# A change to a kernel

A Trainium2 kernel in raw Bass. Each change is traced through the code before it is run; then its result is given, and at the end why.

## The inputs

From the reference program:

~~~python
D_MODEL = 1024
BATCH = 1
SEQ = 256
DEPTH = 2
D_CONV = 256
CONV_WIDTH = 3
D_SSM = 256
SSM_GROUP = 16
N_SSM_GROUPS = D_SSM // SSM_GROUP
SSM_STATE = 64
DT_MIN = 1e-3
DT_MAX = 1e-1
N_Q_HEADS = 8
N_KV_HEADS = 2
HEAD_DIM = 64
D_ATTN = N_Q_HEADS * HEAD_DIM
D_KV = N_KV_HEADS * HEAD_DIM
WINDOW = 128
BLOCK = 128
N_BRANCH = 3
D_FF = 2816
ALPHA = (2 * DEPTH) ** 0.25
BETA = (8 * DEPTH) ** -0.25
LN_EPS = 1e-5
D_IN = 3 * D_CONV + D_SSM + D_ATTN + 2 * D_KV + N_BRANCH * D_MODEL
kernel_name = 'hybrid_gated_conv_s5_swa_macaron_deepnorm'
~~~

The reference program's inputs, by name, type and shape:

~~~text
x: float32 [1, 256, 1024]
ffn1_w_gate: float32 [2, 1024, 2816]
ffn1_w_up: float32 [2, 1024, 2816]
ffn1_w_down: float32 [2, 2816, 1024]
ln1_g: float32 [2, 1024]
ln1_b: float32 [2, 1024]
w_in: float32 [2, 1024, 4864]
conv_w: float32 [2, 3, 256]
conv_b: float32 [2, 256]
ssm_a_re: float32 [2, 16, 64]
ssm_a_im: float32 [2, 16, 64]
ssm_log_dt: float32 [2, 16]
ssm_b_re: float32 [2, 16, 64, 16]
ssm_b_im: float32 [2, 16, 64, 16]
ssm_c_re: float32 [2, 16, 16, 64]
ssm_c_im: float32 [2, 16, 16, 64]
ssm_d: float32 [2, 256]
ssm_w_glu: float32 [2, 256, 256]
attn_sinks: float32 [2, 8]
w_br_conv: float32 [2, 256, 1024]
w_br_ssm: float32 [2, 256, 1024]
w_br_attn: float32 [2, 512, 1024]
w_out: float32 [2, 1024, 1024]
ln2_g: float32 [2, 1024]
ln2_b: float32 [2, 1024]
ffn2_w_gate: float32 [2, 1024, 2816]
ffn2_w_up: float32 [2, 1024, 2816]
ffn2_w_down: float32 [2, 2816, 1024]
ln3_g: float32 [2, 1024]
ln3_b: float32 [2, 1024]
~~~

## The kernel

This version passes the check below. Parts that the changes do not touch are left out, as marked.

~~~python
import math
from contextlib import ExitStack
import concourse.bass as bass
from concourse import mybir
F32 = mybir.dt.float32
F32R = mybir.dt.float32r
BF16 = mybir.dt.bfloat16
ALU = mybir.AluOpType
ACT = mybir.ActivationFunctionType
AX = mybir.AxisListType
P = 128
DEPTH, D, SEQ, DFF = 2, 1024, 256, 2816
KC = D // P
NT = SEQ // P
ALPHA = (2 * DEPTH) ** 0.25
EPS = 1e-5
UPPER_FIRST = (4, 5, 6, 7, 0, 1, 2, 3)
PAIRS = ((4, 5), (6, 7), (0, 1), (2, 3))
SLOTS = 3
CHUNK = 2048
STEPS = DFF // 256
FFN_CHUNKS = 3 * STEPS
PROJ_CHUNKS = 19
MIX_CHUNKS = PROJ_CHUNKS + 8
LAYER_CHUNKS = 2 * FFN_CHUNKS + MIX_CHUNKS
MIX0 = FFN_CHUNKS
# ... lines 27 to 32 stand in the diff
OFF_B, OFF_C, OFF_H, OFF_U, OFF_Q, OFF_K, OFF_G = 0, 256, 512, 768, 1024, 1536, 1792
HD, HEADS = 64, 8
STATE_TILES = 8
MASKED = -3.0e38
# ... lines 37 to 45 left out
for _k in (QA, QB):
    DMAS[MIX0 + _k] = 4
for _k in ATTN + CONV_SSM + (KV, GS):
    DMAS[MIX0 + _k] = 2
LANDED = [16 * sum(DMAS[_j] for _j in range(_k % SLOTS, _k + 1, SLOTS)) for _k in range(LAYER_CHUNKS)]
LANDED_LAYER = [16 * sum(DMAS[_s::SLOTS]) for _s in range(SLOTS)]
N_LN = 96
ROW_ARE, ROW_AIM, ROW_DT, ROW_CW, ROW_CB, ROW_D, N_SMALL = 0, 16, 32, 48, 60, 64, 68
class Events:
    def __init__(self, sem, layer, before=0, unit=1):
        self.sem, self.layer, self.before, self.unit = sem, layer, before, unit
    def at(self, l, n):
        return l * (self.layer * self.unit) + (n + self.before) * self.unit
# ... lines 59 to 64 left out
def trunk(nc, x, ffn1_w_gate, ffn1_w_up, ffn1_w_down, ln1_g, ln1_b, w_in, conv_w, conv_b,
# ... lines 66 to 69 left out
    with ctx:
# ... lines 71 to 80 left out
        w_hi = [sb(f"w_hi{s}", [P, CHUNK], F32R) for s in range(SLOTS)]
        w_lo = [sb(f"w_lo{s}", [P, CHUNK], F32R) for s in range(SLOTS)]
        xT = sb("xT", [P, KC, 2, SEQ], F32R)
# ... lines 84 to 99 left out
        qT, cv_c, cv_h = overlay([("qT", [P, 4, SEQ], F32)], [("cv_c", [P, 2, SEQ], F32), ("cv_h", [P, 2, SEQ], F32)])
# ... lines 101 to 120 left out
        zero_b, uT = overlay([("zero_b", [P, 512], BF16)], [("uT", [P, 2, SEQ], F32)])
# ... lines 122 to 141 left out
        ps = ctx.enter_context(nc.psum_tensor("ps", [P, 8, 512], F32))
        hid_dram = nc.dram_tensor("hid_dram", (4, 32, 4, P), F32, kind="Internal").ap()
        acc = ps[:, 0:4, :].rearrange("p (t h) n -> p t h n", t=NT)
        def sem(name):
            return ctx.enter_context(nc.semaphore(name))
# ... lines 147 to 152 left out
        landed = [sem(f"landed{s}") for s in range(SLOTS)]
# ... lines 154 to 162 left out
        lo_made = Events(sem("lo_made"), LAYER_CHUNKS, before=SLOTS)
        used = Events(sem("used"), LAYER_CHUNKS, before=SLOTS)
# ... lines 165 to 192 left out
        bblk_made = Events(sem("bblk_made"), 1)
        bcT_done = Events(sem("bcT_done"), 1)
        bcT_made = Events(sem("bcT_made"), 1)
        rot_made = Events(sem("rot_made"), 1)
# ... lines 197 to 202 stand in the diff
        exp_made = Events(sem("exp_made"), 1)
        rden_made = Events(sem("rden_made"), 1)
        probs_made = Events(sem("probs_made"), 2)
# ... lines 206 to 229 left out
        sum_made = Events(sem("sum_made"), 2)
        sT_done = Events(sem("sT_done"), 4)
        sum_hi = Events(sem("sum_hi"), 4)
        sum_lo = Events(sem("sum_lo"), 4)
        carried = sem("carried")
        dve_chain, pool_chain = sem("dve_chain"), sem("pool_chain")
        def cols(slot):
            return slot[:, :].rearrange("p (c n) -> p c n", c=KC)
        def wide(slot):
            return slot[:, :].rearrange("p (c n) -> p c n", c=2)
        def paired(slot):
            return slot[:, :].rearrange("p (c n) -> p c n", c=4)
        block = ctx.enter_context(nc.Block())
        @block.sync
        def _(sp):
            first = [w[0].rearrange("(c p) n -> p c n", p=P) for w in (ffn1_w_gate, ffn1_w_up)]
            def first_columns_of(c0, n, slot):
                for i in range(2):
                    yield (paired(raw[slot])[:, c0 % 4:c0 % 4 + n, i * 256:i * 256 + 256], first[i][:, c0:c0 + n, 0:256])
# ... lines 249 to 251 left out
            for dst, src in first_columns_of(4, 2, 0):
                sp.dma_start(dst, src).then_inc(first_landed, 16)
            load_upper(1)
            sp.sem_inc(lo_made.sem, SLOTS)
            sp.sem_inc(used.sem, SLOTS)
            def load(l, k, parts, slot=None):
                slot = k % SLOTS if slot is None else slot
                sp.wait_ge(lo_made.sem, lo_made.at(l, k - SLOTS + 1))
                sp.sem_inc(carried, 1)
                for dst, src in parts(raw[slot]):
                    sp.dma_start(dst, src).then_inc(landed[slot], 16)
            def at_layer(w, l):
                return w[bass.ds(l, 1)].rearrange("a r n -> (a r) n")
            def columns(w, l, c0):
                return lambda r: [(cols(r), at_layer(w, l).rearrange("(c p) n -> p c n", p=P)[:, :, bass.ds(c0, 256)])]
            def gate_up(w_gate, w_up, l, upper, c0):
                def parts(r):
                    for n, w in enumerate((w_gate, w_up)):
# ... lines 270 to 274 left out
            def load_norm(l, g, b):
                for n, v in enumerate((g, b)):
# ... lines 277 to 285 left out
            def load_ffn(l, f, w_gate, w_up, w_down, small, after_steps, before_last):
                k0 = FFN0[f]
                if l == 0 and f == 0:
# ... lines 289 to 291 left out
                    for dst, src in first_columns_of(0, 2, 1):
                        sp.dma_start(dst, src).then_inc(second_landed, 16)
# ... lines 294 to 345 left out
            for l in range(DEPTH):
# ... lines 347 to 383 left out
                for p in range(GATE_PAIRS):
                    load(l, MIX0 + PAIR0 + 2 * p, gate_pair(l, p, 1))
                    load(l, MIX0 + PAIR0 + 2 * p + 1, gate_pair(l, p, 0))
# ... lines 387 to 412 left out
        def _(pe):
            mm = nc.tensor.matmul
            def take(l, k):
                pe.wait_ge(lo_made.sem, lo_made.at(l, k + 1))
            def project(slot, bank):
                h, w = cols(w_hi[slot]), cols(w_lo[slot])
                for m in range(2):
                    o = ps[:, bank, m * SEQ:m * SEQ + SEQ]
                    for i, c in enumerate(UPPER_FIRST):
                        n = slice(m * P, m * P + P)
                        mm(o, h[:, c, n], xT[:, c, 0, :], start=i == 0, stop=False)
# ... lines 424 to 429 stand in the diff
                mm(o, xT[:, c, 0, tok], w, start=False, stop=False, skip_group_check=True)
                return mm(o, xT[:, c, 1, tok], h, start=False, stop=c == UPPER_FIRST[-1], skip_group_check=True)
            def gate_up(hi, lo, t, c, bank):
                h, w = paired(hi)[:, c % 4, :], paired(lo)[:, c % 4, :]
                o, tok = ps[:, bank, :], slice(t * P, t * P + P)
                mm(o, xT[:, c, 0, tok], h, start=c == UPPER_FIRST[0], stop=False, skip_group_check=True)
                mm(o, xT[:, c, 0, tok], w, start=False, stop=False, skip_group_check=True)
                return mm(o, xT[:, c, 1, tok], h, start=False, stop=c == UPPER_FIRST[-1], skip_group_check=True)
            def first_gate_up(l, norm, t, p):
                pe.wait_ge(x_lo.sem, x_lo.at(l, 8 * norm + 4 * t + p + 1))
                hi, lo = (first_w_hi, first_w_lo) if p < 2 else (w_hi[0], w_lo[0])
                for c in PAIRS[p]:
                    last = gate_up(hi, lo, t, c, t)
                if t and p % 2:
                    last.then_inc(used.sem, 1)
            def accumulate(slot, buf, start=False, stop=False, tiles=range(NT), halves=((0, 1),), between=None):
                h, w = wide(w_hi[slot]), wide(w_lo[slot])
                for t in tiles:
                    for half in halves:
                        for c in range(2):
                            tok = slice(t * P, t * P + P)
                            for left, right, first in ((rows_hi, h, True), (rows_hi, w, False), (rows_lo, h, False)):
                                for n in half:
                                    last = mm(acc[:, t, n, :], left[:, buf, c, tok], right[:, c, n * 512:n * 512 + 512],
                                              start=start and first and c == 0,
                                              stop=stop and left is rows_lo and c == 1, skip_group_check=True)
# ... lines 456 to 460 left out
            def transposes(l, norm, t):
                b = 6 - 2 * t
                for c in UPPER_FIRST:
# ... lines 464 to 482 left out
            def gate_up_of_input():
# ... lines 484 to 517 left out
                last.then_inc(used.sem, 1)
# ... lines 519 to 526 left out
                last.then_inc(used.sem, 1)
            def third_of_input():
# ... lines 529 to 535 left out
                last.then_inc(used.sem, 1)
            def ffn(l, f, norm, turn):
# ... lines 538 to 542 left out
                def half(slot, upper):
# ... lines 544 to 548 left out
                    last.then_inc(used.sem, 1)
# ... lines 550 to 577 left out
                accumulate(1, 0, start=True).then_inc(used.sem, 1)
                with pe.Fori(2, STEPS - 1) as i:
                    step(i)
                    down(i)
                    accumulate(1, 0).then_inc(used.sem, 1)
# ... lines 583 to 587 left out
                take(l, k0 + FFN_CHUNKS - 1)
                pe.wait_ge(h_lo.sem, h_lo.at(l, s0 + STEPS))
                accumulate(2, 1, stop=True, tiles=(0,), halves=((0,), (1,))).then_inc(acc_done.sem, 1)
                accumulate(1, 0, tiles=(1,)).then_inc(used.sem, 1)
                pe.wait_ge(h_lo.sem, h_lo.at(l, s0 + STEPS + 1))
                accumulate(2, 1, stop=True, tiles=(1,), halves=((0,),), between=turn)
                accumulate(2, 1, stop=True, tiles=(1,), halves=((1,),)).then_inc(used.sem, 1)
            for l in range(DEPTH):
                ffn(l, 0, -1, lambda: transposes(l, 0, 0))
                def first_products(t, p):
                    pe.wait_ge(x_lo.sem, x_lo.at(l, 4 * t + p + 1))
                    hi, lo = (kv_w_hi, kv_w_lo) if p < 2 else (w_hi[0], w_lo[0])
                    for c in PAIRS[p]:
                        last = gate_up(hi, lo, t, c, t)
                    if t and p % 2:
                        last.then_inc(used.sem, 1)
                take(l, MIX0 + KV)
# ... lines 605 to 609 left out
                take(l, MIX0 + GS)
# ... lines 611 to 615 left out
                        n = (2 * u + ri) * P
                        nc.tensor.transpose(ps[:, 6, n:n + P], b_blk[:, ri, 4 * u:4 * u + 4, :], ident[:, :])
                        last = nc.tensor.transpose(ps[:, 7, n:n + P], c_in[:, u, ri, :, :], ident[:, :])
# ... lines 619 to 628 stand in the diff
                    pe.wait_ge(proj_read.sem, proj_read.at(l, GT - 1))
                    slot = (MIX0 + GT) % SLOTS
                    for t in range(NT):
                        for c in UPPER_FIRST:
                            last = by_token(t, c, w_hi[slot], w_lo[slot], ps[:, 4, t * SEQ:t * SEQ + SEQ])
                    last.then_inc(used.sem, 1)
                def gates_upper(p):
                    take(l, MIX0 + PAIR0 + 2 * p)
                    slot = (MIX0 + PAIR0 + 2 * p) % SLOTS
                    for t in range(NT):
                        pe.wait_ge(proj_read.sem, proj_read.at(l, PAIR0 + 2 * p - 1 + t))
                        for c in range(4, KC):
                            last = gate_up(w_hi[slot], w_lo[slot], t, c, 5 - t)
                    last.then_inc(used.sem, 1)
                def gates_lower(p):
                    take(l, MIX0 + PAIR0 + 2 * p + 1)
                    slot = (MIX0 + PAIR0 + 2 * p + 1) % SLOTS
                    for t in range(NT):
                        for c in range(4):
                            last = gate_up(w_hi[slot], w_lo[slot], t, c, 5 - t)
                        last.then_inc((used if t else tile_done).sem, 1)
                def input_states(g):
                    if g:
# ... lines 652 to 658 stand in the diff
                            last = mm(ps[:, (0, 1, 6, 7)[t], ri * SEQ:ri * SEQ + SEQ], bT[ch, g, ri, :], uT[ch, g, :],
                                      start=True, stop=True, tile_position=(ch.start, 0))
                    last.then_inc(bu_done.sem, 1)
                def output_states(g):
                    pe.wait_ge(x_state_made.sem, x_state_made.at(l, 2 * g + 2))
                    for ri in range(2):
                        for t in range(4):
                            ch = slice(32 * t, 32 * t + 32)
                            last = mm(ps[ch, 2, g * SEQ:g * SEQ + SEQ], cT[:, 4 * g + t, ri, :], sw[:, t // 2, ri, t % 2, :],
                                      start=ri == 0, stop=ri == 1, skip_group_check=True, tile_position=(0, ch.start))
                    last.then_inc(c_done.sem, 1)
                def transpose_probs(S, parts, g0):
                    for g in range(parts // 2):
                        banks = ((6, 7), (0, 1), (2, 3))[g0 + g]
                        for n in range(8):
                            i = 8 * g + n
                            src = S[:, i // 2, (i % 2) * P:(i % 2) * P + P] if parts == 4 else S[:, i, :]
                            for h, b in enumerate(banks):
# ... lines 677 to 680 left out
                def attend(blk):
                    pe.wait_ge(pT_made.sem, pT_made.at(l, 2 if blk else 3))
                    held = probsT if blk else probsT_first
                    for m in range(4):
                        terms = [(j, kb) for kb in range(blk + 1) for j in range(2)]
                        for j, kb in terms:
                            head = m + 4 * j
                            i = 2 * head + kb if blk else head
                            half = slice(HD * j, HD * j + HD)
# ... lines 690 to 704 stand in the diff
                    last = mm(ps[:, head // 2, (head % 2) * SEQ:(head % 2) * SEQ + SEQ],
                              qT[half, head % 4, P:2 * P], kz[half, head // 4, :], start=True, stop=True,
                              tile_position=(half.start, 0))
                last.then_inc(scores_done.sem, 1)
                for head, half in by_pairs:
                    last = mm(ps[:, 6 + head // 4, (head % 4) * P:(head % 4) * P + P],
                              qT[half, head % 4, 0:P], kz[half, head // 4, 0:P], start=True, stop=True,
                              tile_position=(half.start, 0))
                last.then_inc(scores_done.sem, 1)
                chunk(CC)
                pe.wait_ge(s_made.sem, s_made.at(l, 2))
                input_states(0)
                chunk(HH)
                chunk(BB)
# ... lines 719 to 743 left out
                for co in range(2):
                    for c in range(2):
                        last = mm(ps[:, 0, co * SEQ:co * SEQ + SEQ], w_glu[:, c, co * P:co * P + P], sw[:, 0, 0, c, :],
                                  start=c == 0, stop=c == 1)
                last.then_inc(glu_done.sem, 1)
                def branch(half, y, kc, yc, bank, slot):
                    h, w = paired(w_hi[slot]), paired(w_lo[slot])
                    for t in range(NT):
                        o, tok = ps[:, bank + t, :], slice(t * P, t * P + P)
                        for c in kc:
                            left = y[:, c - kc[0] + yc]
                            mm(o, left[:, 0, tok], h[:, c, :], start=c == kc[0], stop=False)
                            mm(o, left[:, 0, tok], w[:, c, :], start=False, stop=False)
                            last = mm(o, left[:, 1, tok], h[:, c, :], start=False, stop=c == kc[-1])
                    return last
                def attention(half):
                    take(l, MIX0 + ATTN[half])
# ... lines 761 to 765 left out
                    branch(half, y_attn, range(4), 0, 2, (MIX0 + ATTN[half]) % SLOTS).then_inc(used.sem, 1)
                def convolution(half):
                    take(l, MIX0 + CONV_SSM[half])
# ... lines 769 to 772 left out
                        pe.wait_ge(bu_made.sem, bu_made.at(l, 4))
                    branch(half, y_cs, range(2), 0, 6, (MIX0 + CONV_SSM[half]) % SLOTS).then_inc(conv_done.sem, 1)
                def states_out(half):
                    if half:
                        pe.wait_ge(br_read.sem, br_read.at(l, 3))
                    else:
                        pe.wait_ge(ys_lo.sem, ys_lo.at(l, 1))
                        pe.wait_ge(proj_read.sem, proj_read.at(l, PROJ_CHUNKS))
                    branch(half, y_cs, range(2, 4), 2, 4, (MIX0 + CONV_SSM[half]) % SLOTS).then_inc(used.sem, 1)
                def turn_sums(half):
                    pe.wait_ge(sum_made.sem, sum_made.at(l, half + 1))
                    for j in range(2):
                        for t in range(NT):
                            for m in range(2):
                                n = (2 * j + m) * P
                                at = m * SEQ + t * P
# ... lines 789 to 791 left out
                def output(j, tiles=range(NT), halves=((0, 1),), between=None):
                    k = MIX0 + OUT[j]
                    take(l, k)
                    pe.wait_ge(sum_lo.sem, sum_lo.at(l, max(j, 1) + 1))
                    return accumulate(k % SLOTS, j % 2, start=j == 0, stop=j == 3, tiles=tiles, halves=halves,
# ... lines 797 to 805 left out
                output(0).then_inc(used.sem, 1)
                output(1, (0,))
                turn_sums(1)
                output(1, (1,)).then_inc(used.sem, 1)
                output(2, (0,))
                output(3, (0,), ((0,), (1,))).then_inc(acc_done.sem, 1)
                output(2, (1,)).then_inc(used.sem, 1)
                output(3, (1,), ((0,),), lambda: transposes(l, 1, 0))
                output(3, (1,), ((1,),)).then_inc(used.sem, 1)
                ffn(l, 1, 1, lambda: transposes(l, 2, 0) if l < DEPTH - 1 else None)
        @block.scalar
        def _(sc_):
            act_ = nc.scalar.activation
            def split(l, k, slot=None, land=None, after=None):
                s = k % SLOTS if slot is None else slot
                n = LANDED[k] if land is None else land
                sc_.wait_ge(landed[s], l * LANDED_LAYER[s] + n)
                sc_.wait_ge(used.sem, used.at(l, (k - SLOTS if after is None else after) + 1))
                nc.scalar.copy(w_hi[s][:, :], raw[s][:, :]).then_inc(hi_made.sem, 1)
            def split_halves(l, stage):
                k = K0[stage] + 1
                sc_.wait_ge(landed[1], l * LANDED_LAYER[1] + LANDED[k])
                sc_.wait_ge(used.sem, used.at(l, k - 1 - SLOTS + 1))
                for n, made in ((slice(0, CHUNK // 2), second_hi), (slice(CHUNK // 2, CHUNK), hi_made)):
                    nc.scalar.copy(w_hi[0][:, n], raw[1][:, n]).then_inc(made.sem, 1)
            def split_first(l, stage):
# ... lines 832 to 835 left out
                nc.scalar.copy(hi[:, :], raw[0][:, :]).then_inc(hi_made.sem, 1)
# ... lines 837 to 857 left out
            def ffn(l, f, following=None):
                k0, s0, b0 = FFN0[f], f * (STEPS + 1), f * (STEPS - 1)
                def pair(k):
                    return used.sem, used.at(l, k + 1)
                if l == 0 and f == 0:
                    sc_.wait_ge(landed[2], LANDED[2])
                    nc.scalar.copy(w_hi[2][:, 0:CHUNK // 2], raw[2][:, 0:CHUNK // 2]).then_inc(third_hi, 1)
                    nc.scalar.copy(w_hi[2][:, CHUNK // 2:CHUNK], raw[2][:, CHUNK // 2:CHUNK]).then_inc(hi_made.sem, 1)
# ... lines 866 to 891 left out
            def x_split(ks, t):
                tok = slice(t * P, t * P + P)
                nc.scalar.copy(xT[:, ks, 0, tok], xTf[:, ks, tok]).then_inc(x_hi.sem, 1)
# ... lines 895 to 915 left out
            def turn_input():
                def cast(t, upper):
                    made = tp_upper if upper else tp_made
                    ks, tok = (slice(4, KC) if upper else slice(0, 4)), slice(t * P, t * P + P)
                    sc_.wait_ge(made.sem, t + 1)
                    nc.scalar.copy(xT[:, ks, 0, tok], ps[:, 6 - 2 * t + upper, :].rearrange("p (c n) -> p c n", c=4)
# ... lines 922 to 926 left out
                for c in range(2):
                    nc.scalar.copy(paired(first_w_hi)[:, c, :], paired(raw[0])[:, c, :]).then_inc(first_hi, 1)
                cast(1, 1)
                sc_.wait_ge(landed[0], LANDED[0])
                nc.scalar.copy(paired(first_w_hi)[:, 2:4, :], paired(raw[0])[:, 2:4, :]).then_inc(hi_made.sem, 1)
# ... lines 932 to 934 left out
                nc.scalar.copy(w_hi[0][:, 0:CHUNK // 2], raw[1][:, 0:CHUNK // 2]).then_inc(second_hi.sem, 1)
                sc_.wait_ge(landed[1], LANDED[1])
                nc.scalar.copy(w_hi[0][:, CHUNK // 2:CHUNK], raw[1][:, CHUNK // 2:CHUNK]).then_inc(hi_made.sem, 1)
            for l in range(DEPTH):
                if l == 0:
                    turn_input()
                ffn(l, 0, (l, 1))
                norm(l, 0)
                def bank(k):
# ... lines 944 to 950 stand in the diff
                def gate(p, t):
                    if t:
                        sc_.wait_ge(used.sem, used.at(l, MIX0 + PAIR0 + 2 * p + 2))
                    else:
                        sc_.wait_ge(tile_done.sem, tile_done.at(l, p + 1))
                    act_(gates[:, p + 1, t, :], ps[:, 5 - t, :], ACT.Sigmoid).then_inc(proj_read.sem, 1)
                def states(q):
# ... lines 958 to 961 left out
                    nc.scalar.copy(bu[:, q % 2], ps[:, b:b + 2, :].rearrange("p b (r t) -> p b r t", r=2)
# ... lines 963 to 967 left out
                def probs_out(g):
# ... lines 969 to 971 left out
                    nc.scalar.copy(held[:, i:i + 8, :].rearrange("p i (h q) -> p h i q", h=2),
                                   ps[:, b:b + 2, :].rearrange("p h (i q) -> p h i q", i=8)).then_inc(pT_made.sem, 1)
                def attn_hi(n, blk):
                    sc_.wait_ge(pv_done.sem, pv_done.at(l, n))
                    nc.scalar.copy(y_attn[:, :, 0, blk * P:blk * P + P], ps[:, 3, :].rearrange("p (m q) -> p m q", m=4)
                                   ).then_inc(ya_hi.sem, 1)
                split(l, MIX0 + 2)
                split(l, MIX0 + 3, after=MIX0 + 1)
                if l == 0:
                    sc_.wait_ge(consts_made, 1)
                sc_.wait_ge(used.sem, used.at(l, MIX0 + GS + 1))
                kv = ps[:, 0:2, 0:SEQ]
                nc.scalar.copy(k_tok, kv[:, :, 0:P])
# ... lines 985 to 991 stand in the diff
                nc.scalar.copy(bT[:, :, :, :], b_ps)
                cT_ = cT[:, :, :, :].rearrange("p (u q) r n -> p u q r n", u=2)
                for h in range(2):
                    half, n = slice(HD * h, HD * h + HD), slice(16 * h, 16 * h + 16)
                    nc.scalar.copy(cT_[half, :, :, 0, n], c_ps[half, :, 0, :, h, :])
                    last = nc.scalar.mul(cT_[half, :, :, 1, n], c_ps[half, :, 1, :, h, :], -1.0)
                last.then_inc(bcT_made.sem, 1)
# ... lines 999 to 1004 stand in the diff
                split(l, MIX0 + 6)
                read(UU, uT[:, :, :])
                split(l, MIX0 + 7)
                read(CC, cv_c[:, :, :])
                split(l, MIX0 + 8)
                states(0)
                sc_.wait_ge(negm_made.sem, negm_made.at(l, 1))
                for blk, S in ((1, S1), (0, S0)):
# ... lines 1013 to 1015 left out
                    if blk:
                        read(HH, cv_h[:, :, :])
                        split(l, MIX0 + 9)
                act_(esink[:, :, :], esink[:, :, :], ACT.Exp).then_inc(exp_made.sem, 1)
                sc_.wait_ge(x_made.sem, x_made.at(l, 2))
                read(BB, cv_b[:, :, :])
                split(l, MIX0 + 10)
                gate_first(GT, ps[:, 4, :].rearrange("p (t n) -> p t n", t=NT), gates[:, 0, :, SEQ:2 * SEQ])
                split(l, MIX0 + 11)
# ... lines 1025 to 1027 left out
                split(l, MIX0 + 12)
# ... lines 1029 to 1033 left out
                split(l, MIX0 + 13)
                states(2)
                attn_hi(1, 1)
                split(l, MIX0 + 14)
# ... lines 1038 to 1040 left out
                split(l, MIX0 + 15)
                split(l, MIX0 + 16)
                gate(2, 0)
                gate(2, 1)
                split(l, MIX0 + 17)
                sc_.wait_ge(yc_made.sem, yc_made.at(l, 1))
                nc.scalar.copy(y_cs[:, 0:2, 0, :], cv_h[:, :, :]).then_inc(yc_hi.sem, 1)
# ... lines 1048 to 1060 left out
                nc.scalar.copy(y_cs[:, 2:4, 0, :], td[:, 1]).then_inc(ys_hi.sem, 1)
                split(l, MIX0 + 21)
                def sum_hi_(j):
                    sc_.wait_ge(sT_done.sem, sT_done.at(l, j + 1))
                    if j >= 2:
                        sc_.wait_ge(used.sem, used.at(l, MIX0 + OUT[j - 2] + 1))
                    bank = (0, 1, 6, 7)[j]
# ... lines 1068 to 1085 left out
        def _(pool):
# ... lines 1087 to 1107 left out
            for l in range(DEPTH):
                pool.wait_ge(cur_made.sem, cur_made.at(l, 1))
                n = 1
                while n < SEQ:
                    k = min(STATE_TILES, 512 // n)
                    for t in range(0, STATE_TILES, k):
# ... lines 1114 to 1128 left out
                        pool.wait_ge(pool_chain, links.next())
                        tt(rot_s[:, tl, n:2 * n], t0, t1, ALU.add).then_inc(pool_chain, 1)
                        pool.wait_ge(pool_chain, links.next())
                    n *= 2
                pool.sem_inc(rot_made.sem, 1)
                deviations(l, 0)
                pool.wait_ge(proj_read.sem, proj_read.at(l, HH + 1))
                tt(cv_z[:, :, 2:SEQ + 2], cv_c[:, :, :], cv_h[:, :, :], ALU.mult).then_inc(cz_made.sem, 1)
                deviations(l, 1)
                deviations(l, 2)
        @block.vector
        def _(dve):
            links = Chain()
            tt, ts, stt = nc.vector.tensor_tensor, nc.vector.tensor_scalar, nc.vector.scalar_tensor_tensor
            copy = nc.vector.tensor_copy
            def f32(t):
                return t.bitcast(F32)
            def rest(l, k, slot=None):
                s = k % SLOTS if slot is None else slot
                dve.wait_ge(hi_made.sem, hi_made.at(l, k + 1))
                tt(w_lo[s][:, :], raw[s][:, :], f32(w_hi[s][:, :]), ALU.subtract).then_inc(lo_made.sem, 1)
            def rest_halves(l, stage):
                k = K0[stage] + 1
                def half(lower):
# ... lines 1153 to 1157 left out
                    tt(w_lo[0][:, n], raw[1][:, n], f32(w_hi[0][:, n]), ALU.subtract).then_inc(made.sem, 1)
                return half
            def rest_first(l, stage, between=None):
                dve.wait_ge(hi_made.sem, hi_made.at(l, K0[stage] + 1))
                hi, lo = (kv_w_hi, kv_w_lo) if stage == 1 else (first_w_hi, first_w_lo)
                for n in (slice(0, CHUNK // 2), slice(CHUNK // 2, CHUNK)):
                    last = tt(lo[:, n], raw[0][:, n], f32(hi[:, n]), ALU.subtract)
# ... lines 1165 to 1167 left out
            def hidden(l, n, bank=4, tiles=slice(0, NT)):
                dve.wait_ge(silu_made.sem, silu_made.at(l, n))
                tt(hid[:, :, :].rearrange("p m (t n) -> p t m n", t=NT)[:, tiles],
                   act[:, tiles, :].rearrange("p t (m n) -> p t m n", m=2),
                   ps[:, bank + tiles.start:bank + tiles.stop, 256:512].rearrange("p t (m n) -> p t m n", m=2), ALU.mult
# ... lines 1173 to 1231 left out
            def x_rest(l, norm_, t, p):
                dve.wait_ge(x_hi.sem, x_hi.at(l, norm_ * 8 + 4 * t + p + 1))
                ks, tok = slice(PAIRS[p][0], PAIRS[p][1] + 1), slice(t * P, t * P + P)
                tt(xT[:, ks, 1, tok], xTf[:, ks, tok], f32(xT[:, ks, 0, tok]), ALU.subtract).then_inc(x_lo.sem, 1)
            def norm(l, norm_, k, scale, second=None, final=False, gap=None):
# ... lines 1237 to 1242 left out
                def deviation(t):
# ... lines 1244 to 1247 left out
                    ts(veps[:, t:t + 1], mv[:, t, 1:2], EPS / scale ** 2, None, ALU.add).then_inc(var_made.sem, 1)
# ... lines 1249 to 1271 left out
                def last_used():
                    dve.wait_ge(used.sem, used.at(l, k + 1))
# ... lines 1274 to 1331 left out
            def turn_input():
                def low(t, upper, n):
                    ks, tok = (slice(4, KC) if upper else slice(0, 4)), slice(t * P, t * P + P)
                    dve.wait_ge(x_hi.sem, n)
                    tt(xT[:, ks, 1, tok], ps[:, 6 - 2 * t + upper, :].rearrange("p (c n) -> p c n", c=4),
                       f32(xT[:, ks, 0, tok]), ALU.subtract).then_inc(x_lo.sem, 2)
# ... lines 1338 to 1353 left out
            def third_of_input():
                for n, made, then in ((slice(0, CHUNK // 2), (third_hi, 1), third_lo),
                                      (slice(CHUNK // 2, CHUNK), (hi_made.sem, hi_made.at(0, 3)), lo_made.sem)):
                    dve.wait_ge(*made)
                    tt(w_lo[2][:, n], raw[2][:, n], f32(w_hi[2][:, n]), ALU.subtract).then_inc(then, 1)
# ... lines 1359 to 1364 left out
            def vectors():
                dve.wait_ge(pro_tp, 1)
                copy(lnT[:, :, :, :].rearrange("p n l c -> p (n l c)"), ps[:, 7, 0:N_LN])
                copy(smallT[:, :], ps[:, 7, P:P + N_SMALL]).then_inc(pro_small, 1)
                dve.wait_ge(pro_small, 1)
            def scaled_back(l, norm_):
# ... lines 1371 to 1375 left out
                tt(xtok[:, :, :], xtok[:, :, :], shift, ALU.add).then_inc(x_made.sem, 1)
            for l in range(DEPTH):
# ... lines 1378 to 1389 left out
                def discretise():
# ... lines 1391 to 1399 left out
                    dve.wait_ge(dve_chain, after(ts(sc[:, 5, :], sc[:, 4, :], 1.0 / TWO_PI, ROUND, ALU.mult, ALU.add)))
# ... lines 1401 to 1407 left out
                    dve.wait_ge(dve_chain, after(tt(sc[:, 5, :], sc[:, 5, :], sc[:, 6, :], ALU.add)))
# ... lines 1409 to 1411 left out
                    dve.wait_ge(dve_chain, after(ts(cos, sc[:, 5, :], -2.0, 1.0, ALU.mult, ALU.add)))
                    copy(rot_c[:, :, 0], cos)
                    copy(rot_s[:, :, 0], sin).then_inc(cur_made.sem, 1)
# ... lines 1415 to 1469 left out
                def scan(q):
                    for ri in range(2):
                        for t in range(2):
                            last = nc.vector.tensor_tensor_scan(
                                bu[:, q % 2, t, ri, :], st_cur[:, 0, 2 * q + t:2 * q + t + 1].to_broadcast([P, SEQ]),
                                sw[:, q % 2, ri, t, :], 0.0, ALU.mult, ALU.add)
                    last.then_inc(z_made.sem, 1)
                def turn_out(q):
# ... lines 1478 to 1480 left out
                    tt(sw[:, q % 2, 1], td[:, :, 1, :], tp[:, :, 0, :], ALU.add).then_inc(x_state_made.sem, 1)
                def scaled_scores(S, n, bank, keys):
# ... lines 1483 to 1485 left out
                    src = ps[:, bank:bank + HEADS * k // 512, :].rearrange("p b (h k) -> p (b h) k", k=k)
                    stt(S[:, :, :], src, HD ** -0.5, band, ALU.mult, ALU.add).then_inc(s_made.sem, 1)
# ... lines 1488 to 1492 left out
                def gated(n, b, half, done):
                    dve.wait_ge(*done)
                    g = gates[:, 2 * b + half, :, :]
                    bank = (6, 4, 2)[b]
                    tt(g, g, ps[:, bank:bank + 2, :], ALU.mult).then_inc(br_read.sem, 1)
                    dve.wait_ge(br_read.sem, br_read.at(l, n))
                def chunk_done(k):
                    return used.sem, used.at(l, MIX0 + k + 1)
                def added(half, b):
                    g = gates[:, half, :, :]
                    return tt(g, g, gates[:, 2 * b + half, :, :], ALU.add)
                def sum_rest(j):
                    dve.wait_ge(sum_hi.sem, sum_hi.at(l, j + 1))
                    bank = (0, 1, 6, 7)[j]
                    tt(rows_lo[:, j % 2], ps[:, bank, :].rearrange("p (m t) -> p m t", m=2), f32(rows_hi[:, j % 2]),
# ... lines 1508 to 1518 stand in the diff
                scaled_scores(S0, 2, 6, slice(P, 2 * P))
                dve.wait_ge(s_made.sem, s_made.at(l, 2))
                nc.vector.tensor_reduce(mx[:, 1, :], S1[:, :, :], AX.X, ALU.max)
                lo(7)
# ... lines 1523 to 1529 left out
                tt(esink[:, :, :], both, negm[:, :, :], ALU.add).then_inc(negm_made.sem, 1)
                turn_in(0)
                lo(8)
                scan(0)
                lo(9)
                turn_out(0)
                dve.wait_ge(exp_made.sem, exp_made.at(l, 1))
                tt(psum_p[:, :, :], psum_p[:, :, :], esink[:, :, :], ALU.add).then_inc(dve_chain, 1)
                dve.wait_ge(dve_chain, links.next())
                nc.vector.reciprocal(rden[:, :, :], psum_p[:, :, :]).then_inc(rden_made.sem, 1)
                lo(10)
                turn_in(1)
                lo(11)
                scan(1)
                lo(12)
                turn_out(1)
                lo(13)
                dve.wait_ge(cz_made.sem, cz_made.at(l, 1))
                dve.wait_ge(proj_read.sem, proj_read.at(l, BB + 1))
                for c in range(2):
                    y = cv_c[:, c, :]
                    ts(y, cv_z[:, c, 0:SEQ], cw_cur[:, 0, c:c + 1], cb_cur[:, c:c + 1], ALU.mult, ALU.add).then_inc(dve_chain, 1)
                    dve.wait_ge(dve_chain, links.next())
                    for w in (1, 2):
                        stt(y, cv_z[:, c, w:w + SEQ], cw_cur[:, w, c:c + 1], y, ALU.mult, ALU.add).then_inc(dve_chain, 1)
                        dve.wait_ge(dve_chain, links.next())
                tt(cv_h[:, :, :], cv_c[:, :, :], cv_b[:, :, :], ALU.mult).then_inc(yc_made.sem, 1)
                turn_in(2)
                lo(14)
                attn_rest(1, 1)
                scan(2)
                lo(15)
                turn_out(2)
                lo(16)
                turn_in(3)
                lo(17)
                scan(3)
                turn_out(3)
                lo(18)
# ... lines 1569 to 1572 left out
                for c in range(2):
                    last = stt(td[:, 0, c, :], uT[:, c, :], d_cur[:, c:c + 1], ps[:, 2, c * SEQ:c * SEQ + SEQ],
                               ALU.mult, ALU.add)
                last.then_inc(yd_made.sem, 1)
                lo(19)
                lo(20)
                dve.wait_ge(glu_sig.sem, glu_sig.at(l, 1))
                tt(td[:, 1], sw[:, 0, 0], td[:, 0], ALU.mult).then_inc(ys_made.sem, 1)
                dve.wait_ge(ys_hi.sem, ys_hi.at(l, 1))
                tt(y_cs[:, 2:4, 1, :], td[:, 1], f32(y_cs[:, 2:4, 0, :]), ALU.subtract).then_inc(ys_lo.sem, 1)
                lo(21)
                dve.wait_ge(proj_read.sem, proj_read.at(l, PROJ_CHUNKS))
                gated(1, 2, 0, chunk_done(ATTN[0]))
                lo(22)
                gated(2, 0, 0, (conv_done.sem, conv_done.at(l, 1)))
                added(0, 2).then_inc(dve_chain, 1)
                dve.wait_ge(dve_chain, links.next())
                gated(3, 1, 0, chunk_done(CONV_SSM[0]))
                added(0, 1).then_inc(sum_made.sem, 1)
                lo(23)
                gated(4, 2, 1, chunk_done(ATTN[1]))
# ... lines 1594 to 1596 left out
                lo(24)
                added(1, 2).then_inc(dve_chain, 1)
                dve.wait_ge(dve_chain, links.next())
                gated(6, 1, 1, chunk_done(CONV_SSM[1]))
                added(1, 1).then_inc(sum_made.sem, 1)
                lo(25)
                lo(26)
# ... lines 1604 to 1634 left out
~~~

## The check

Each version is built for the chip and then run in the instruction-level simulator with its race detector on. The run must end, and the outputs must be finite and agree with the reference within bounds. A version can fail by a data race, a semaphore race, a deadlock, NaN or inf, wrong values, a read of memory that it has not written, or a refusal by the build. The simulator fills memory that was never written with NaN and refuses most reads of bytes that still belong to an earlier tile.

## Change 1, to the kernel above

~~~diff
--- before.py
+++ after.py
@@ -27,6 +27,7 @@
 FFN0 = (0, FFN_CHUNKS + MIX_CHUNKS)
 KV, GS, QA, QB, UU, CC, HH, BB, GT, PAIR0 = range(10)
 GATE_PAIRS = 5
+HALF_BANKS = {QA: 2, QB: 6, UU: 4}
 ATTN, CONV_SSM = (19, 21), (20, 22)
 OUT = (23, 24, 25, 26)
 K0 = (0, MIX0, FFN0[1])
@@ -197,6 +198,7 @@
         kT_done = Events(sem("kT_done"), 1)
         kz_made = Events(sem("kz_made"), 1)
         proj_read = Events(sem("proj_read"), PROJ_CHUNKS)
+        halves_added = Events(sem("halves_added"), 3)
         scores_done = Events(sem("scores_done"), 2)
         s_made = Events(sem("s_made"), 2)
         negm_made = Events(sem("negm_made"), 1)
@@ -424,6 +426,16 @@
                         mm(o, h[:, c, n], xT[:, c, 1, :], start=False, stop=False)
                         last = mm(o, w[:, c, n], xT[:, c, 0, :], start=False, stop=i == KC - 1)
                 last.then_inc(used.sem, 1)
+            def project_halves(slot, bank):
+                h, w = cols(w_hi[slot]), cols(w_lo[slot])
+                for m in range(2):
+                    for i, c in enumerate(UPPER_FIRST):
+                        n = slice(m * P, m * P + P)
+                        mm(ps[:, bank + m, :], h[:, c, n], xT[:, c, :, :].rearrange("p a t -> p (a t)"),
+                           start=i == 0, stop=False, skip_group_check=True)
+                        last = mm(ps[:, bank + m, 0:SEQ], w[:, c, n], xT[:, c, 0, :],
+                                  start=False, stop=i == KC - 1, skip_group_check=True)
+                last.then_inc(used.sem, 1)
             def by_token(t, c, hi, lo, o):
                 h, w, tok = cols(hi)[:, c, :], cols(lo)[:, c, :], slice(t * P, t * P + P)
                 mm(o, xT[:, c, 0, tok], h, start=c == UPPER_FIRST[0], stop=False, skip_group_check=True)
@@ -619,10 +631,15 @@
                 last.then_inc(bcT_done.sem, 1)
                 for p in range(4):
                     first_products(1, p)
+                def halves(k):
+                    take(l, MIX0 + k)
+                    project_halves((MIX0 + k) % SLOTS, HALF_BANKS[k])
                 def chunk(k):
                     take(l, MIX0 + k)
-                    if k >= UU:
+                    if k > HH:
                         pe.wait_ge(proj_read.sem, proj_read.at(l, k - 1))
+                    else:
+                        pe.wait_ge(halves_added.sem, halves_added.at(l, 3))
                     project((MIX0 + k) % SLOTS, 4 + k % 2)
                 def gate_by_token():
                     take(l, MIX0 + GT)
@@ -652,7 +669,7 @@
                         pe.wait_ge(bu_made.sem, bu_made.at(l, 2))
                         pe.wait_ge(pT_made.sem, pT_made.at(l, 2))
                     else:
-                        pe.wait_ge(proj_read.sem, proj_read.at(l, UU + 1))
+                        pe.wait_ge(halves_added.sem, halves_added.at(l, 3))
                     for ri in range(2):
                         for t in range(4):
                             ch = slice(32 * t, 32 * t + 32)
@@ -690,15 +707,15 @@
                             last = mm(ps[half, 3, m * P:m * P + P], vz[:, kb, j, half], held[:, i, :],
                                       start=kb == 0, stop=kb == blk, skip_group_check=True, tile_position=(0, half.start))
                     last.then_inc(pv_done.sem, 1)
-                chunk(QA)
+                halves(QA)
                 pe.wait_ge(proj_read.sem, proj_read.at(l, GS + 1))
                 for t in range(NT):
                     last = nc.tensor.transpose(ps[:, 0, t * P:t * P + P], k_tok[:, t, :], ident[:, :])
                 last.then_inc(kT_done.sem, 1)
-                chunk(QB)
-                chunk(UU)
-                pe.wait_ge(proj_read.sem, proj_read.at(l, QB + 1))
                 pe.wait_ge(bcT_made.sem, bcT_made.at(l, 1))
+                halves(QB)
+                halves(UU)
+                pe.wait_ge(halves_added.sem, halves_added.at(l, 2))
                 pe.wait_ge(kz_made.sem, kz_made.at(l, 1))
                 by_pairs = [(m + 4 * j, slice(HD * j, HD * j + HD)) for m in range(4) for j in range(2)]
                 for head, half in by_pairs:
@@ -944,7 +961,11 @@
                     return ps[:, 4 + k % 2, :]
                 def read(k, dst):
                     sc_.wait_ge(used.sem, used.at(l, MIX0 + k + 1))
-                    nc.scalar.copy(dst, bank(k).rearrange("p (m t) -> p m t", m=2)).then_inc(proj_read.sem, 1)
+                    if k in HALF_BANKS:
+                        b = HALF_BANKS[k]
+                        nc.scalar.copy(dst, ps[:, b:b + 2, 0:SEQ]).then_inc(proj_read.sem, 1)
+                    else:
+                        nc.scalar.copy(dst, bank(k).rearrange("p (m t) -> p m t", m=2)).then_inc(proj_read.sem, 1)
                 def gate_first(k, src, dst):
                     sc_.wait_ge(used.sem, used.at(l, MIX0 + k + 1))
                     act_(dst, src, ACT.Sigmoid).then_inc(proj_read.sem, 1)
@@ -985,7 +1006,6 @@
                 nc.scalar.copy(vz[:, :, 0, 0:HD], kv[:, :, P:P + HD])
                 nc.scalar.copy(vz[:, :, 1, HD:P], kv[:, :, P + HD:2 * P]).then_inc(proj_read.sem, 1)
                 gate_first(GS, ps[:, 0:2, SEQ:2 * SEQ], gates[:, 0, :, 0:SEQ])
-                split(l, MIX0 + 4)
                 sc_.wait_ge(bcT_done.sem, bcT_done.at(l, 1))
                 b_ps = ps[:, 6, :].rearrange("p (u r s) -> p u r s", u=2, r=2)
                 c_ps = ps[:, 7, :].rearrange("p (u r q h c) -> p u r q h c", u=2, r=2, q=4, h=2)
@@ -999,6 +1019,7 @@
                 sc_.wait_ge(kT_done.sem, kT_done.at(l, 1))
                 nc.scalar.copy(kz[0:HD, 0, :], ps[0:HD, 0, 0:SEQ])
                 nc.scalar.copy(kz[HD:P, 1, :], ps[HD:P, 0, 0:SEQ]).then_inc(kz_made.sem, 1)
+                split(l, MIX0 + 4)
                 read(QA, qT[:, 0:2, :])
                 split(l, MIX0 + 5)
                 read(QB, qT[:, 2:4, :])
@@ -1508,11 +1529,19 @@
                        ALU.subtract).then_inc(sum_lo.sem, 1)
                 def lo(k):
                     rest(l, MIX0 + k)
+                def added_half(k, dst):
+                    dve.wait_ge(proj_read.sem, proj_read.at(l, k + 1))
+                    b = HALF_BANKS[k]
+                    tt(dst, dst, ps[:, b:b + 2, SEQ:2 * SEQ], ALU.add).then_inc(halves_added.sem, 1)
                 lo(2)
                 lo(3)
                 scaled_back(l, 0)
-                for k in range(4, 7):
-                    lo(k)
+                lo(4)
+                lo(5)
+                added_half(QA, qT[:, 0:2, :])
+                added_half(QB, qT[:, 2:4, :])
+                lo(6)
+                added_half(UU, uT[:, :, :])
                 if l == 0:
                     dve.wait_ge(consts_made, 1)
                 scaled_scores(S1, 1, 0, slice(0, 2 * P))
~~~

### Trace

1. The diff in order.
   - `HALF_BANKS = {QA: 2, QB: 6, UU: 4}`.
   - New semaphore `halves_added`, 3 per layer.
   - New `project_halves`: PE, two banks per chunk, 512 columns each.
   - PE `halves(k)`; `chunk(k)` waits on `proj_read` only for k > HH, otherwise on `halves_added` 3.
   - `input_states(0)` waits on `halves_added` 3 instead of `proj_read` UU+1.
   - PE order: `halves(QA)`, kT transposes, `bcT_made` wait, `halves(QB)`, `halves(UU)`, then `halves_added` 2 replaces the `proj_read` QB+1 wait.
   - ScalarE `read` takes columns 0:256 of two banks for QA, QB, UU.
   - ScalarE `split(l, MIX0 + 4)` moves behind the kz copies.
   - VectorE `added_half` adds columns 256:512 into `qT` or `uT`, among `lo(4)`, `lo(5)`, `lo(6)`.

2. Shapes and arithmetic. `xT[:, c, :, :]` is [128, 2, 256] and adjacent, so "p a t -> p (a t)" gives 512 contiguous columns. The output `ps[:, bank + m, :]` is 512 fp32, exactly one bank. Columns 0:256 collect h·x_hi, columns 256:512 collect h·x_lo, and the second matmul adds w·x_hi into 0:256. After the VectorE add the sum is the same three terms that `project` formed.

3. Written bits for m=0 of QA, bank 2. At i=0 (c=4), start=True clears the bank and writes all 512 columns; the w matmul with start=False adds to 0:256, whose bits are set. The middle trip c=0 (i=4) adds to both ranges. At i=7 (c=3), the wide matmul has stop=False and the narrow one stop=True. Does the missing stop on 256:512 spoil the read? The Trainium skill's PSUM page says `last_mm` has no observable effect, and both matmuls carry `skip_group_check=True`. For m=1 the bank is 3, so its start clears nothing of m=0.

4. Are QA's banks 2 and 3 free? They are the t=1 half of `acc`. PE reaches `halves(QA)` only after `first_products(1, p)`, whose last wait is `x_lo` 4+3+1 = 8. That value follows the transposes of the normalised t=1 tokens, made from the sums that read those banks. The norm body is partly left out; the printed order supports the banks being read. `scaled_back` prints only an `xtok` operation, and its remaining lines are left out.

5. Are QB's banks 6 and 7 free? They hold the `b_blk` and `c_in` transposes. ScalarE reads them as `b_ps` and `c_ps`, and the last `nc.scalar.mul` increments `bcT_made`. PE now waits `bcT_made.at(l, 1)` before `halves(QB)`. The moved wait covers exactly the new use.

6. UU's banks 4 and 5 last held the t=1 transposes, read before `x_lo` 8. Passing chunks QA and QB wrote these same banks at an earlier point. QA and QB no longer touch them, so no reader of those intervenes.

7. Who overwrites the new banks?
   - Scores for heads 0..7 write banks 0..3, then banks 6 and 7. Before them PE waits `halves_added` 2, which means VectorE finished QA's banks 2,3 and QB's banks 6,7. Each of those adds had waited for ScalarE's copy through `proj_read` 3 and 4, so both readers are done. Bank 0 is covered by `kz_made`.
   - CC writes bank 5 and HH bank 4, both after `halves_added` 3, which closes UU.
   - BB writes bank 5 and waits `proj_read.at(l, 6)`: KV 1, GS 2, QA 3, QB 4, UU 5, CC 6. CC has been read.
   - `gate_by_token` waits 7, HH's read of bank 4.

8. Can two engines meet in a bank? For QA, PE finishes (`used`), ScalarE copies, then VectorE adds behind `proj_read` 3. QB and UU have the same chain. While VectorE is in 2,3, ScalarE may be in 6,7 and PE in 4,5, which are distinct. The kT transposes use bank 0, after `proj_read` GS+1 and GS's read.

9. Deadlock, values within a layer.
   - PE runs QA, which needs lo(2), then kT after `proj_read` 2, then waits `bcT_made`.
   - ScalarE runs gate_first(GS), the bcT copies (PE already gave `bcT_done`), then kz on `kT_done`, which PE gave before waiting `bcT_made`. Then split 4 needs `used` of chunk 1, already there. Then read(QA), and split 5 on `used` of QA.
   - PE's QB needs lo(3), which does not depend on split 4. UU needs lo(4), after split 4.
   - VectorE's lo(5) needs split 5, which needs QA only. added_half(QA), added_half(QB) need reads 3 and 4; lo(6) needs split 6, on `used` of QB; added_half(UU) needs read 5, on `used` of UU, which needs only lo(4).
   - PE's scores need `halves_added` 2, and CC needs 3 and lo(5). Nothing before those adds waits for scores or CC. VectorE turns to `scaled_scores` only after all three adds. No cycle.

10. Does moving split 4 disturb the counts? `hi_made` still rises in the order 2, 3, 4, 5, 6, and `used` in QA, QB, UU order. SP's load of chunk 7 waits lo(4), which is merely later.

11. `qT` shares bytes with `cv_c` and `cv_h`. Could read(CC) overwrite `qT` too early? It waits `used` of CC, which PE issues after the scores; the skill's TensorE page says matmuls complete in program order. The adds into `qT` precede the scores through `halves_added` 2.

12. `uT` readers: `input_states(0)` waits `halves_added` 3. The later `stt(td[:, 0, c, :], uT...)` is on VectorE, after many waits that depend on PE work behind that count. read(UU) writes `uT` at its old place, so the overlay with `zero_b` gains no earlier writer.

13. Legality of `tt(dst, dst, ps[...])`: [128, 2, 256] on all operands, one PSUM input, fp32, output over the same elements as input 0. The semaphore has one incrementing engine, and layer 1 waits 5 and 6, matching `Events(…, 3)`.

14. Weighing. No fault is found. The riskiest new access is PE's overwrite of banks 2, 3, 6, 7 by the scores while VectorE reads the x_lo halves; `pe.wait_ge(halves_added.sem, halves_added.at(l, 2))` closes it. Some doubt stays with the omitted norm lines for banks 2 and 3. The forecast is that the version passes.

Verdict before the run: it passes the check (chance of passing: 88 in 100).

### Result

The version passed the check.

## Why change 1 passed

A near version was refused by the build:

~~~text
AssertionError: tensor_tensor: in0 and in1 cannot both be in PSUM; an instruction reads at most one non-scalar input from PSUM (copy one to SBUF first)
  line 1658, in kernel: trunk(nc, *args)
  line 1156, in trunk: @block.vector
  line 1537, in _: halves_sum(QA, qT[:, 0:2, :])
  line 1531, in halves_sum: tt(dst, ps[:, b:b + 2, 0:SEQ], ps[:, b:b + 2, SEQ:2 * SEQ], ALU.add).then_inc(halves_added.sem, 1)
~~~

From that version to this one (the hunks that bear on the fault; 11 others are left out):

~~~diff
--- before.py
+++ after.py
@@ -965,5 +962,9 @@
                 def read(k, dst):
                     sc_.wait_ge(used.sem, used.at(l, MIX0 + k + 1))
-                    nc.scalar.copy(dst, bank(k).rearrange("p (m t) -> p m t", m=2)).then_inc(proj_read.sem, 1)
+                    if k in HALF_BANKS:
+                        b = HALF_BANKS[k]
+                        nc.scalar.copy(dst, ps[:, b:b + 2, 0:SEQ]).then_inc(proj_read.sem, 1)
+                    else:
+                        nc.scalar.copy(dst, bank(k).rearrange("p (m t) -> p m t", m=2)).then_inc(proj_read.sem, 1)
                 def gate_first(k, src, dst):
                     sc_.wait_ge(used.sem, used.at(l, MIX0 + k + 1))
@@ -1020,6 +1021,9 @@
                 nc.scalar.copy(kz[HD:P, 1, :], ps[HD:P, 0, 0:SEQ]).then_inc(kz_made.sem, 1)
                 split(l, MIX0 + 4)
+                read(QA, qT[:, 0:2, :])
                 split(l, MIX0 + 5)
+                read(QB, qT[:, 2:4, :])
                 split(l, MIX0 + 6)
+                read(UU, uT[:, :, :])
                 split(l, MIX0 + 7)
                 read(CC, cv_c[:, :, :])
@@ -1526,8 +1530,8 @@
                 def lo(k):
                     rest(l, MIX0 + k)
-                def halves_sum(k, dst):
-                    dve.wait_ge(*chunk_done(k))
+                def added_half(k, dst):
+                    dve.wait_ge(proj_read.sem, proj_read.at(l, k + 1))
                     b = HALF_BANKS[k]
-                    tt(dst, ps[:, b:b + 2, 0:SEQ], ps[:, b:b + 2, SEQ:2 * SEQ], ALU.add).then_inc(halves_added.sem, 1)
+                    tt(dst, dst, ps[:, b:b + 2, SEQ:2 * SEQ], ALU.add).then_inc(halves_added.sem, 1)
                 lo(2)
                 lo(3)
@@ -1535,8 +1539,8 @@
                 lo(4)
                 lo(5)
-                halves_sum(QA, qT[:, 0:2, :])
-                halves_sum(QB, qT[:, 2:4, :])
+                added_half(QA, qT[:, 0:2, :])
+                added_half(QB, qT[:, 2:4, :])
                 lo(6)
-                halves_sum(UU, uT[:, :, :])
+                added_half(UU, uT[:, :, :])
                 if l == 0:
                     dve.wait_ge(consts_made, 1)
~~~

The easiest place to break is the merge of the two halves. `project_halves` leaves h·x_hi plus w·x_hi in columns 0:256 and h·x_lo in columns 256:512 of each of two banks, so both addends start in PSUM. The near version added them in one instruction, `tt(dst, ps[:, b:b + 2, 0:SEQ], ps[:, b:b + 2, SEQ:2 * SEQ], ALU.add)`. The build refused it: "in0 and in1 cannot both be in PSUM". The PSUM page gives the same limit of one PSUM tensor input for VectorE and adds that the chip would read the second as zeros with no error.

Here ScalarE first runs `nc.scalar.copy(dst, ps[:, b:b + 2, 0:SEQ])`, then VectorE waits `proj_read.at(l, k + 1)` and runs `tt(dst, dst, ps[:, b:b + 2, SEQ:2 * SEQ], ALU.add)`. Only one input is in PSUM, and the wait orders the copy before the add, in `dst` and in the banks.

The later overwrites are ordered too. The scores follow `halves_added` 2, and CC, HH and `input_states(0)` follow 3. QB's banks 6 and 7 are written only after `bcT_made`. The near version stopped at the build, so its run says nothing about these waits.

The trace in hindsight. The forecast was right. Step 13 meets the point that the near version's message proves, "one PSUM input". Steps 5, 7, 8 and 9 close the bank reuse and the moved split. Recounted: `x_lo` 8, `proj_read` 3, 4 and 5 for QA, QB and UU, 6 for BB, 7 for the gate by token, and `halves_added` 5 and 6 in layer 1 all hold. Step 14 ranks the score overwrite as the riskiest access, while the near version fell at the operand rule of step 13. Steps 4 and 6 rest partly on left-out norm lines for banks 2 to 5, and step 12 on waits it does not name. The clean run with the race detector settles those doubts for the simulator only.

To carry over. When a change splits a matmul sum over two PSUM column ranges and merges them on VectorE, check that the merge has at most one PSUM tensor input, that the copy of the other half is waited for, and that every later writer of those banks waits for the merge.
